# A change to a kernel

A Trainium2 kernel in raw Bass. Each change is traced through the code before it is run; then its result is given, and at the end why.

## The inputs

From the reference program:

~~~python
D_MODEL = 1024
BATCH = 1
SEQ = 1024
DEPTH = 2
N_MIXERS = 3
EPS = 1e-6
NEG_BIG = -1e30
POOL_WINDOWS = (2, 4, 8, 16)
POOL_WIDTH = 2 * D_MODEL
POOL_GROUP = POOL_WIDTH // len(POOL_WINDOWS)
ATT_GROUPS = ((128, 1), (512, 4), (2048, 16))
ATT_HEAD_DIM = 128
ATT_HEADS = D_MODEL // ATT_HEAD_DIM
ATT_WIDTH = ATT_HEADS * ATT_HEAD_DIM
ROPE_DIM = ATT_HEAD_DIM // 4
ROPE_THETA = 500000.0
RET_HEADS = 4
RET_QK_DIM = D_MODEL // RET_HEADS
RET_V_DIM = 2 * D_MODEL // RET_HEADS
RET_QK = RET_HEADS * RET_QK_DIM
RET_V = RET_HEADS * RET_V_DIM
RET_CHUNK = 128
RET_THETA = 10000.0
RET_DECAY_BASE = 5.0
N_POOL_LAYERS = len(range(0, DEPTH, N_MIXERS))
N_ATT_LAYERS = len(range(1, DEPTH, N_MIXERS))
N_RET_LAYERS = len(range(2, DEPTH, N_MIXERS))
kernel_name = "hybrid_pool_dilattn_retention_encoder"
F32 = jnp.float32
_drawn_inputs = setup_inputs
def setup_inputs(seed: int = 0) -> dict:
    key = jax.random.key(seed)
    ks = jax.random.split(key, 20)
    n_g = len(ATT_GROUPS)
    def dense(k, shape, fan_in):
        return jax.random.normal(k, shape, F32) * (fan_in ** -0.5)
    def gain(k, shape):
        return 1.0 + 0.02 * jax.random.normal(k, shape, F32)
    x = jax.random.normal(ks[0], (BATCH, SEQ, D_MODEL), F32)
    pool_norm = gain(ks[1], (N_POOL_LAYERS, D_MODEL))
    pool_w_in = dense(ks[2], (N_POOL_LAYERS, D_MODEL, 2 * POOL_WIDTH), D_MODEL)
    pool_w_group = dense(ks[3], (N_POOL_LAYERS, len(POOL_WINDOWS), POOL_GROUP, POOL_GROUP), POOL_GROUP)
    pool_scale = gain(ks[4], (N_POOL_LAYERS, POOL_WIDTH))
    pool_w_out = dense(ks[5], (N_POOL_LAYERS, POOL_WIDTH, D_MODEL), POOL_WIDTH)
    att_norm = gain(ks[6], (N_ATT_LAYERS, D_MODEL))
    att_w_in = dense(ks[7], (N_ATT_LAYERS, D_MODEL, 3 * n_g * ATT_WIDTH + ATT_WIDTH), D_MODEL)
    att_q_norm = gain(ks[8], (N_ATT_LAYERS, n_g, ATT_HEAD_DIM))
    att_k_norm = gain(ks[9], (N_ATT_LAYERS, n_g, ATT_HEAD_DIM))
    att_w_out = dense(ks[10], (N_ATT_LAYERS, ATT_WIDTH, D_MODEL), ATT_WIDTH)
    ret_norm = gain(ks[11], (N_RET_LAYERS, D_MODEL))
    ret_w_in = dense(ks[12], (N_RET_LAYERS, D_MODEL, 4 * RET_QK + 2 * RET_V), D_MODEL)
    ret_decay = (RET_DECAY_BASE + jnp.arange(RET_HEADS, dtype=F32))[None, None, :] \
        + 0.1 * jax.random.normal(ks[13], (N_RET_LAYERS, 2, RET_HEADS), F32)
    ret_w_out = dense(ks[14], (N_RET_LAYERS, RET_V, D_MODEL), RET_V)
    return {"x": x,
            "pool_norm": pool_norm, "pool_w_in": pool_w_in, "pool_w_group": pool_w_group,
            "pool_scale": pool_scale, "pool_w_out": pool_w_out,
            "att_norm": att_norm, "att_w_in": att_w_in, "att_q_norm": att_q_norm,
            "att_k_norm": att_k_norm, "att_w_out": att_w_out,
            "ret_norm": ret_norm, "ret_w_in": ret_w_in, "ret_decay": ret_decay, "ret_w_out": ret_w_out}
def setup_inputs(seed=0):
    import zlib
    import numpy as np
    out = dict(_drawn_inputs(seed))
    spreads = {}
    factors = {'pool_norm': 3.948,
     'pool_scale': 6.204,
     'att_norm': 8.0,
     'att_q_norm': 8.0,
     'att_k_norm': 8.0}
    for name, (base, spread) in spreads.items():
        noise = np.random.default_rng([zlib.crc32(name.encode()), seed]).standard_normal(out[name].shape)
        drawn = base * np.exp(spread * noise) if base else spread * noise
        out[name] = __import__('jax').numpy.asarray(drawn.astype(out[name].dtype))
    for name, factor in factors.items():
        out[name] = (out[name] * factor).astype(out[name].dtype)
    return out
~~~

## The kernel

This version passes the check below. Parts that the changes do not touch are left out, as marked.

~~~python
from contextlib import ExitStack
import concourse.bass as bass
from concourse import mybir
F32 = mybir.dt.float32
F32R = mybir.dt.float32r
I32 = mybir.dt.int32
ALU = mybir.AluOpType
ACT = mybir.ActivationFunctionType
AX_X = mybir.AxisListType.X
P = 128
EPS = 1e-6
ROPE = 32
SIDE = 64
STRIDE = (1, 4, 8)
WINDOWS = (2, 4, 8, 16)
PAD = 8
def encoder_program(nc, x, pool_norm, pool_w_in, pool_w_group, pool_scale, pool_w_out, att_norm, att_w_in,
                    att_q_norm, att_k_norm, att_w_out, ident_d, mask0_d, mask1_d, mask2_d, cos_d, sin_d,
                    edge_d, out):
    T, D = x.shape[1], x.shape[2]
    TB, KD = T // P, D // P
    PW = pool_w_out.shape[1]
    NG = len(WINDOWS)
    GB = PW // NG // P
    HD = P
    H = D // HD
    NA = len(STRIDE)
    HALF = 4
    SCALE = float(HD) ** -0.5
    TPAD = T + SIDE
    KW = T + 2 * SIDE
    NCHUNK = (H // HALF) * NA
    Q, K, V = range(3)
    PARTS = (K, V, Q)
    x2 = x[0]
# ... lines 36 to 38 left out
    x1_d = nc.dram_tensor("x1_spill", (T, D), F32, kind="Internal").ap()
# ... lines 40 to 46 left out
    unit_of = {}
    def add(key, src, k, n):
        unit_of[key] = len(units)
        units.append((src, k, n))
    for g in range(NG):
        def wout_units(gg, pair):
            for i in range(2):
                add(("O", gg, pair, i), cols(w_out0, 0, D, gg * GB + 2 * pair + i, 1), 1, D)
        def wgroup_unit(pair):
            add(("M", g, pair), cols(pool_w_group[0, g], 256 * pair, 256, 0, GB), GB, 256)
        def win_unit(kind, c):
            add((kind, g, c), cols(w_in0, (g * GB + c) * P + (PW if kind == "G" else 0), P, 0, KD), KD, P)
        win_unit("U", 0)
        if g:
            wout_units(g - 1, 1)
        for c in range(1, GB):
            win_unit("U", c)
# ... lines 64 to 70 left out
    wout_units(NG - 1, 1)
    UNITS0 = len(units)
    for half in range(H // HALF):
        for g in range(NA):
            for part in PARTS:
                base = (g * 3 + part) * D + half * HALF * HD
                for i in range(4):
                    add(("A", half * NA + g, part, i), cols(w_in1, base, HALF * HD, 2 * i, 2), 2, HALF * HD)
    for h in range(H):
        add(("Y", h), cols(w_in1, 3 * NA * D + h * HD, P, 0, KD), KD, P)
    for hf in range(2):
        for i in range(4):
            add(("Z", hf, i), cols(w_out1, hf * 512, 512, 2 * i, 2), 2, 512)
# ... lines 84 to 88 left out
    with ctx:
        def sb(name, shape, dt, stack=ctx):
            return stack.enter_context(nc.sbuf_tensor(name, shape, dt))
# ... lines 92 to 96 left out
        hTh = sb("hTh", [P, KD, TPAD], F32R)
        hTl = sb("hTl", [P, KD, TPAD], F32R)
# ... lines 99 to 101 left out
        edge = sb("edge", [P, NG, 2, 8], F32)
        pscale = sb("pscale", [P, PW // P], F32)
        ss = sb("ss", [P, TB], F32)
        var = sb("var", [P, TB], F32)
        tmp = sb("tmp", [P, TB], F32)
        rstd = sb("rstd", [P, TB], F32)
        with ExitStack() as l0:
# ... lines 109 to 117 stand in the diff
        with ExitStack() as l1:
# ... lines 119 to 131 stand in the diff
                cosb = sb("cosb", [P, NA, TB, ROPE], F32, la)
                sinb = sb("sinb", [P, NA, TB, ROPE], F32, la)
                cosw = sb("cosw", [P, TB, ROPE], F32, la)
                sinw = sb("sinw", [P, TB, ROPE], F32, la)
                wrow = sb("wrow", [P, 2 * NA, ROPE], F32, la)
# ... lines 137 to 148 stand in the diff
                yo = sb("yo", [P, 2, 512], F32, ly)
            with ExitStack() as ly:
                gate = sb("gate", [P, H, T], F32, ly)
                mixed = sb("mixed", [P, H, T], F32, ly)
            fm = uf[0:HALF * TB, NA, 0:NA * P].rearrange("p (g c) -> p g c", g=NA)
            fden = uf[0:HALF * TB, NA + 1, 0:NA * P].rearrange("p (g c) -> p g c", g=NA)
            ftot = uf[0:HALF * TB, NA + 2, 0:P]
            uf2 = gate[:, H - 3:H, :].rearrange("p a (b c) -> p (a b) c", b=2)
        pair = [ctx.enter_context(nc.psum_tensor(f"pair{i}", [P, 1024], F32)) for i in range(4)]
        def bank(i):
            return pair[i // 2][:, 512 * (i % 2):512 * (i % 2) + 512]
        def wview(u, lo):
            src, k, n = units[u]
            t = w0 if u < UNITS0 else w1
            return t[:, slot(u), 1 if lo else 0, :].rearrange("p (k c) -> p k c", k=k)
        xin = [sem(f"xin{i}") for i in range(TB)]
        raw_in = [sem(f"raw_in{i}") for i in range(RAW)]
        w_hi, w_lo, w_used = sem("w_hi"), sem("w_lo"), sem("w_used")
        const_in, zero_set = sem("const_in"), sem("zero_set")
        nw_in = sem("nw_in")
        sq_done, xn_done = sem("sq_done"), sem("xn_done")
        xt_done, hhi_done, hlo_done, hpad_done = sem("xt_done"), sem("hhi_done"), sem("hlo_done"), sem("hpad_done")
        u_done, g_done, m_done, o_done = sem("u_done"), sem("g_done"), sem("m_done"), sem("o_done")
        u_copied, d_ready, dhi_done, diff_done = sem("u_copied"), sem("d_ready"), sem("dhi_done"), sem("diff_done")
        silu_done, z_ready, zhi_done, z_done, o_added = (sem("silu_done"), sem("z_ready"), sem("zhi_done"),
                                                         sem("z_done"), sem("o_added"))
        x1_out = sem("x1_out")
        acon_in, kpad_set, wcol_set = sem("acon_in"), sem("kpad_set"), sem("wcol_set")
        proj_done, qsq_done = sem("proj_done"), sem("qsq_done")
        qn_done, rope_done, qt_done, qkT_done, v_done = (sem("qn_done"), sem("rope_done"), sem("qt_done"),
                                                         sem("qkT_done"), sem("v_done"))
# ... lines 180 to 193 left out
        jobs = []
        for g in range(NG):
            jobs.append(("U", g, 0))
            if g:
                jobs += [("O", g - 1, 1, tb) for tb in range(TB)]
            jobs += [("U", g, c) for c in range(1, GB)]
            jobs += [("G", g, 0), ("M", g, 0), ("G", g, 1), ("M", g, 1), ("G", g, 2)]
            jobs += [("O", g, 0, tb) for tb in range(TB)]
            jobs += [("M", g, 2), ("G", g, 3), ("M", g, 3)]
        jobs += [("O", NG - 1, 1, tb) for tb in range(TB)]
        pair_of = {j: n % 4 for n, j in enumerate(jobs)}
        for n, j in enumerate(jobs[-TB:]):
            pair_of[j] = n % 3
        users = [None] * 4
        before = {}
        for j in jobs:
# ... lines 210 to 212 left out
        def released(job):
            kind, g = job[0], job[1]
            if kind == "U":
# ... lines 216 to 220 left out
            return o_added, 2 * TB * g + TB * job[2] + job[3] + 1
        key_of = {n: key for key, n in unit_of.items()}
        def unit_released(u):
            key = key_of[u]
            kind, g = key[0], key[1]
            if kind == "U":
                return u_done, GB * g + key[2] + 1
# ... lines 228 to 235 left out
            n, i = (3 * g + PARTS.index(key[2]), key[3]) if kind == "A" else (3 * NCHUNK + g, key[2])
# ... lines 237 to 239 left out
        def mask_of(g, b):
            if g == 0:
                return mask0[:, 0 if b == 0 else (2 if b == TB - 1 else 1), :]
            return mask1[:, b % 2, :] if g == 1 else mask2[:, :]
# ... lines 244 to 250 left out
            return [(b - 1) % TB, b] if g == 0 else ([b - b % 2, b - b % 2 + 1] if g == 1 else [b])
        def tokens(t, kd, g, b, part):
            if g == 0:
                s = P * b + (SIDE if part == V else 0)
                return t[:, kd, s:s + P]
            s = b // 2 + 4 * P * (b % 2) if g == 1 else b
# ... lines 257 to 262 stand in the diff
        def attended(t):
            t -= 2
            if 0 <= t < NT and tile_at(t)[1] == Q:
                return TB * (t // (3 * TB)) + t % TB
            return None
        def slots(t):
            a, z = attended(t), attended(t - 1)
            for i in range(4):
                s = 4 * a + i if a is not None else None
                if s is not None:
                    first = 4 * TB * (a // TB)
                    yield s, s - 1 if s > first else None, s - 2 if s > first + 1 else None
                elif z is not None and i < 2:
# ... lines 276 to 281 left out
        v_steps = [t + 1 for t in range(NT // 2, NT) if tile_at(t)[1] == V]
# ... lines 283 to 291 left out
        def _(sp):
            def load_stats(half, groups):
                for g in groups:
                    sp.wait_ge(st_out, 16 * 2 * (NA * half + g + 1))
                    for s, t in enumerate((fm, fden)):
                        if g == 0:
                            sp.dma_start(t[:, g, :], st_d[g, s, HALF * half:HALF * half + HALF].rearrange(
                                "h (t j) -> (h t) j", t=TB)).then_inc(f_in, 16)
                            continue
# ... lines 301 to 310 left out
            def load_outputs(m):
                h, hf = m // 2, m % 2
# ... lines 313 to 316 left out
                elif m < H:
                    sp.wait_ge(o_out, 16 * m)
                elif m == H:
                    for i in range(2):
                        sp.wait_ge(u_out[i], 16 * NCHUNK * TB // 2)
                elif m == H + 1:
# ... lines 323 to 325 left out
                for g in range(NA):
                    r = STRIDE[g]
                    src = u_d[g, h].rearrange("e (r f j) -> e r f j", r=r, f=2)[:, :, hf, :]
                    sp.dma_start(buf[:, g, :].rearrange("p (r j) -> p r j", r=r), src).then_inc(arrived, 16)
            def load_factors(m):
                h, hf = m // 2, m % 2
                buf, arrived, _ = merge_buffer(m)
                sp.dma_start(buf[:, NA:2 * NA, :],
                             f_d[:, h, 512 * hf:512 * hf + 512].unsqueeze(0).to_broadcast([P, NA, 512])).then_inc(arrived, 16)
# ... lines 335 to 337 left out
            def store_merged(m):
                h, hf = m // 2, m % 2
                sp.wait_ge(merged, m + 1)
                sp.dma_start(o_d[h, :, 512 * hf:512 * hf + 512], uf[:, 0, :]).then_inc(o_out, 16)
# ... lines 342 to 345 left out
            for u, (src, k, n) in enumerate(units):
                if u >= RAW:
                    sp.wait_ge(w_lo, u - RAW + 1)
# ... lines 349 to 354 left out
                elif key == ("A", NA, Q, 1):
                    exchange(0)
                elif key == ("A", NA, Q, 3):
                    exchange(1, 2)
                elif key == ("A", NA + 1, V, 3):
                    exchange(3)
                elif key == ("A", NA + 1, Q, 1):
                    exchange(4)
                elif key == ("A", NA + 1, Q, 3):
                    exchange(5, 6)
                elif key == ("A", NA + 2, V, 3):
# ... lines 366 to 368 left out
                elif key == ("Y", 5):
# ... lines 370 to 377 left out
                elif key == ("Y", 6):
                    load_merge(H + 4)
                    load_merge(H + 5)
                elif key == ("Y", 7):
# ... lines 382 to 384 left out
        def _(pool):
            nc.gpsimd.memset(zero[:, :], 0.0).then_inc(zero_set, 1)
            pool.wait_ge(zero_set, 1)
            for u in range(NU):
# ... lines 389 to 392 left out
                elif u < UNITS0 + R1:
                    if u < UNITS0 + 4:
                        pool.wait_ge(m_done, GB * NG)
# ... lines 396 to 402 left out
                nc.gpsimd.tensor_tensor(hi, r, zero[:, 0:1].to_broadcast([P, 1024]), ALU.add).then_inc(w_hi, 1)
                pool.wait_ge(w_hi, u + 1)
                nc.gpsimd.tensor_tensor(lo, r, hi.bitcast(F32), ALU.subtract).then_inc(w_lo, 1)
        @block.tensor
        def _(pe):
            def three(out, lh, ll, rh, rl, first, last):
                nc.tensor.matmul(out, lh, rh, start=first, stop=False)
                nc.tensor.matmul(out, lh, rl, start=False, stop=False)
                return nc.tensor.matmul(out, ll, rh, start=False, stop=last)
            def transpose_x(layer, tb):
                n = layer * TB + tb
                pe.wait_ge(xn_done, n + 1)
                if tb:
                    pe.wait_ge(hlo_done, n)
                elif layer:
                    pe.wait_ge(*released(before["x"]))
                buf = (bufU, bufS)[tb % 2]
# ... lines 420 to 445 stand in the diff
                pr = pair_of[job]
# ... lines 447 to 453 stand in the diff
                    u = unit_of[("M", g, c // 2)]
                    pe.wait_ge(w_lo, u + 1)
                    pe.wait_ge(diff_done, GB * (g + 1))
                    last = features_by_tokens(u, pr, GB, tok(diffh), tok(diffl), P * (c % 2))
                    last.then_inc(m_done, 1)
                else:
                    po, tb = job[2], job[3]
                    us = [unit_of[("O", g, po, i)] for i in range(2)]
                    if tb == 0:
                        pe.wait_ge(w_lo, us[1] + 1)
                        pe.wait_ge(z_done, GB * g + 2 * po + 2)
                    for i in range(2):
                        for hf in range(2):
                            last = three(pair[pr][:, 512 * hf:512 * hf + 512], zh[:, i, P * tb:P * tb + P],
# ... lines 468 to 484 stand in the diff
                        pe.wait_ge(qn_done, qk_number(cc, pp_, bb) + 1)
                if b == 0:
# ... lines 487 to 493 stand in the diff
                elif b == TB - 1:
                    last.then_inc(w_used, 1)
            def transpose_qk(t):
                c, part, b = tile_at(t)
                n = qk_number(c, part, b)
                pe.wait_ge(rope_done, n + 1)
                if n:
                    pe.wait_ge(qkT_done, n)
                for h in range(HALF):
                    last = nc.tensor.transpose(bank(2)[:, P * h:P * h + P], qn[:, n % 2, P * h:P * h + P], ident[:, :])
                last.then_inc(qt_done, 1)
            def scores(n):
# ... lines 506 to 510 left out
                nc.tensor.matmul(bank(5 + n % 2)[:, 0:kn], qT[:, b % 2, h, :], kT[:, h, k0:k0 + kn],
                                 start=True, stop=True).then_inc(s_done, 1)
            def transpose_p(n):
# ... lines 514 to 517 left out
                for i in range(key_cols(c % NA, b)[1] // P):
                    last = nc.tensor.transpose(bank(3 + n % 2)[:, P * i:P * i + P], pp[:, n % 2, P * i:P * i + P],
                                               ident[:, :])
                last.then_inc(ptr_done, 1)
            def values(n):
                c, h, b = block_at(n)
                if b == 0 and h == 0:
                    pe.wait_ge(v_done, TB * (c + 1))
                pe.wait_ge(pt_ready, n + 1)
                if h == 0 and n:
                    pe.wait_ge(u_evac, n // HALF)
                vb = value_blocks(c % NA, b)
                for i, v in enumerate(vb):
# ... lines 531 to 538 stand in the diff
                    if s is not None:
                        scores(s)
                    if tp is not None:
                        transpose_p(tp)
                    if pv is not None:
                        values(pv)
                if attended(t) is None and attended(t - 1) is not None:
                    pe.wait_ge(qkT_done, qk_number(*tile_at(min(t - 2, NT - 1))) + 1)
                    nc.tensor.transpose(bank(2)[0:2 * HALF * TB, 0:P],
                                        stat[:, :, :, :].rearrange("p s h b -> p (s h b)"),
                                        ident[:, :]).then_inc(stT_done, 1)
                    pe.wait_ge(st_evac, attended(t - 1) // TB + 1)
                if 1 <= t <= NT and tile_at(t - 1)[1] != V:
                    transpose_qk(t - 1)
            for h in range(H):
                u = unit_of[("Y", h)]
                pe.wait_ge(w_lo, u + 1)
                if h == 3:
                    pe.wait_ge(u_evac, NCHUNK * TB)
                elif h > 3:
                    pe.wait_ge(ysilu_done, h - 3)
                last = features_by_tokens(u, h % 4, KD, tok(hTh), tok(hTl))
                last.then_inc(yg_done, 1)
            for hf in range(2):
                for tb in range(TB):
                    n = hf * TB + tb
                    if tb == 0:
                        pe.wait_ge(w_lo, unit_of[("Z", hf, 3)] + 1)
# ... lines 567 to 572 left out
                    for i in range(4):
                        u = unit_of[("Z", hf, i)]
                        for k in range(2):
# ... lines 576 to 578 left out
                            last = three(bank(n % 2), yh[:, hh, P * tb:P * tb + P], yl[:, hh, P * tb:P * tb + P],
                                         wview(u, False)[:, k, :], wview(u, True)[:, k, :], hh == 0, hh == H - 1)
                        if tb == TB - 1 and i < 3:
                            last.then_inc(w_used, 1)
                    last.then_inc(z1_done, 1)
        @block.vector
        def _(dve):
# ... lines 586 to 597 left out
            def add_out(g, po, tbs=range(TB)):
                for tb in tbs:
                    n = 2 * TB * g + TB * po + tb
                    dve.wait_ge(o_done, n + 1)
                    nc.vector.tensor_tensor(xs[:, tb, :], pair[pair_of[("O", g, po, tb)]][:, :], xs[:, tb, :],
                                            ALU.add).then_inc(o_added, 1)
            def norm_x(layer):
                def lows(tb):
                    n = layer * TB + tb
                    dve.wait_ge(hhi_done, n + 1)
                    nc.vector.tensor_tensor(hTl[:, :, P * tb:P * tb + P],
                                            pair[3][:, :].rearrange("p (k c) -> p k c", k=KD),
                                            hTh[:, :, P * tb:P * tb + P].bitcast(F32), ALU.subtract).then_inc(hlo_done, 1)
                for tb in range(TB):
                    n = layer * TB + tb
                    if layer:
                        add_out(NG - 1, 1, (tb,))
                    if tb == 0:
                        dve.wait_ge(nw_in, 16 * (layer + 1))
                    dve.wait_ge(sq_done, n + 1)
                    c = slice(tb, tb + 1)
                    link(nc.vector.tensor_scalar(var[:, c], ss[:, c], 1.0 / D, EPS, ALU.mult, ALU.add))
                    inverse_root(var[:, c], tmp[:, c], rstd[:, c])
                    buf = (bufU, bufS)[tb % 2]
                    nc.vector.scalar_tensor_tensor(out=buf[:, 0:D], in0=xs[:, tb, :], scalar=rstd[:, c],
                                                   in1=bufG[:, :], op0=ALU.mult, op1=ALU.mult).then_inc(xn_done, 1)
# ... lines 624 to 626 left out
                if layer == 1:
                    dve.wait_ge(hlo_done, TB + 1)
                    nc.vector.tensor_copy(hTl[:, :, T:TPAD], hTl[:, :, 0:SIDE].bitcast(F32)).then_inc(hpad_done, 1)
            norm_x(0)
            dve.wait_ge(const_in, 16 * 3)
            def pool_block(g, c):
# ... lines 633 to 647 left out
                nc.vector.scalar_tensor_tensor(out=mid, in0=mid, scalar=1.0 / w, in1=pair[pair_of[("U", g, c)]][:, :],
# ... lines 649 to 655 left out
            def z_block(g, c):
# ... lines 657 to 659 left out
                nc.vector.scalar_tensor_tensor(out=bufG[:, :], in0=pair[pair_of[("M", g, c)]][:, :],
# ... lines 661 to 668 left out
            for g in range(NG):
                pool_block(g, 0)
                if g:
                    add_out(g - 1, 1)
                for c in range(1, GB):
                    pool_block(g, c)
                z_block(g, 0)
                z_block(g, 1)
                add_out(g, 0)
                z_block(g, 2)
                z_block(g, 3)
# ... lines 680 to 685 stand in the diff
            def fold(g, part):
                i = NA * (part == K) + g
                hr = ROPE // 2
                w = wrow[:, i, :].unsqueeze(1)
                nc.vector.tensor_tensor(cosw[:, :, :], cosb[:, g, :, :], w.to_broadcast([P, TB, ROPE]), ALU.mult)
                nc.vector.tensor_tensor(sinw[:, :, 0:hr], sinb[:, g, :, 0:hr],
                                        w[:, :, hr:].to_broadcast([P, TB, hr]), ALU.mult)
                link(nc.vector.tensor_tensor(sinw[:, :, hr:], sinb[:, g, :, hr:],
                                             w[:, :, 0:hr].to_broadcast([P, TB, hr]), ALU.mult))
            def norm_scale(t):
                n = qk_number(*tile_at(t))
                x4 = qn[:, n % 2, :].rearrange("p (h e) -> p h e", h=HALF)
                dve.wait_ge(qsq_done, n + 1)
                link(nc.vector.tensor_reduce(qss[:, :], x4, AX_X, ALU.add))
                link(nc.vector.tensor_scalar(qvar[:, :], qss[:, :], 1.0 / HD, EPS, ALU.mult, ALU.add))
                inverse_root(qvar[:, :], qtmp[:, :], qrstd[:, :])
# ... lines 702 to 708 stand in the diff
            def rotate(t):
                n, b = qk_number(*tile_at(t)), t % TB
                x4 = qn[:, n % 2, :].rearrange("p (h e) -> p h e", h=HALF)
                hr = ROPE // 2
                cw, sw = cosw[:, b, :].unsqueeze(1), sinw[:, b, :].unsqueeze(1)
                nc.vector.tensor_tensor(ropeA[:, :, :], x4[:, :, 0:ROPE], cw.to_broadcast([P, HALF, ROPE]), ALU.mult)
                nc.vector.tensor_tensor(ropeB[:, :, 0:hr], x4[:, :, hr:ROPE],
                                        sw[:, :, 0:hr].to_broadcast([P, HALF, hr]), ALU.mult)
                link(nc.vector.tensor_tensor(ropeB[:, :, hr:], x4[:, :, 0:hr],
                                             sw[:, :, hr:].to_broadcast([P, HALF, hr]), ALU.mult))
                nc.vector.tensor_tensor(x4[:, :, 0:ROPE], ropeA[:, :, :], ropeB[:, :, :], ALU.add).then_inc(rope_done, 1)
            def row_max(n):
# ... lines 721 to 727 left out
                nc.vector.tensor_tensor_reduce(pp[:, n % 2, 0:kn], bank(5 + n % 2)[:, 0:kn], mask_of(c % NA, b), -SCALE,
                                               3e38, ALU.add, ALU.min, stat[:, 0, h, b:b + 1]).then_inc(masked, 1)
            def take_pt(n):
# ... lines 731 to 735 left out
                nc.vector.tensor_copy(pt[:, n % 2, 0:kn], bank(3 + n % 2)[:, 0:kn]).then_inc(pt_ready, 1)
# ... lines 737 to 742 left out
            def factors(half):
# ... lines 744 to 756 left out
                for g in range(NA):
                    last = nc.vector.tensor_tensor(natural(fden[:, g, :], g), grouped(fm, g), natural(ftot, g),
                                                   ALU.mult)
                last.then_inc(f_ready, 1)
            def merge(m):
# ... lines 762 to 771 left out
                h, hf = m // 2, m % 2
                out = uf[:, 0, :] if m < H else mixed[:, h, 512 * hf:512 * hf + 512]
                link(nc.vector.tensor_tensor(buf[:, NA, :], buf[:, NA, :], buf[:, NA + 1, :], ALU.add))
                nc.vector.tensor_tensor(out, buf[:, NA, :], buf[:, NA + 2, :], ALU.add).then_inc(merged, 1)
            for t in range(NT + 3):
                c, part, b = tile_at(t - 1) if 1 <= t <= NT else (0, V, 1)
                stages = []
                if part != V:
                    if b == 0:
                        fold(c % NA, part)
                    stages = [norm_scale, norm_apply, rotate]
                for i, (s, tp, pv) in enumerate(slots(t)):
                    if s is not None:
                        row_max(s)
                    if tp is not None:
# ... lines 787 to 798 left out
            for h in range(H):
# ... lines 800 to 808 left out
                for hf in range(2):
                    half_ = slice(512 * hf, 512 * hf + 512)
                    nc.vector.tensor_tensor(yo[:, hf, :], mixed[:, h, half_], gate[:, h, half_],
                                            ALU.mult).then_inc(y_ready, 1)
                for hf in range(2):
                    half_ = slice(512 * hf, 512 * hf + 512)
                    dve.wait_ge(yhi_done, 2 * h + hf + 1)
                    nc.vector.tensor_tensor(yl[:, h, half_], yo[:, hf, :], yh[:, h, half_].bitcast(F32),
                                            ALU.subtract).then_inc(y_done, 1)
            for n in range(2 * TB):
                dve.wait_ge(x1_in[n % 3], 16 * (n // 3 + 1))
                dve.wait_ge(z1_done, n + 1)
                s = n % 3
                nc.vector.tensor_tensor(uf[:, s, :], bank(n % 2), uf[:, s, :], ALU.add).then_inc(out_ready, 1)
# ... lines 823 to 836 stand in the diff
                    act.wait_ge(xt_done, n + 1)
                    nc.scalar.activation(hTh[:, :, P * tb:P * tb + P],
                                         pair[3][:, :].rearrange("p (k c) -> p k c", k=KD),
                                         ACT.Copy).then_inc(hhi_done, 1)
                for tb in range(TB):
                    n = layer * TB + tb
                    if layer == 0:
                        act.wait_ge(xin[tb], 16)
# ... lines 845 to 850 stand in the diff
                    nc.scalar.activation(buf[:, 0:D], xs[:, tb, :], ACT.Square,
                                         accum_out=ss[:, tb:tb + 1]).then_inc(sq_done, 1)
                    if tb >= 1:
                        highs(tb - 1)
                highs(TB - 1)
                if layer == 1:
                    act.wait_ge(hhi_done, TB + 1)
                    nc.scalar.activation(hTh[:, :, T:TPAD], hTh[:, :, 0:SIDE].bitcast(F32),
                                         ACT.Copy).then_inc(hpad_done, 1)
            norm_x(0)
            for g in range(NG):
                for c in range(GB):
                    n = GB * g + c
                    act.wait_ge(u_done, n + 1)
# ... lines 865 to 868 left out
                    nc.scalar.activation(bufU[:, PAD:PAD + T], pair[pair_of[("U", g, c)]][:, :],
                                         ACT.Copy).then_inc(u_copied, 1)
# ... lines 871 to 874 left out
                    nc.scalar.activation(diffh[:, c, :], fin[:, PAD:PAD + T], ACT.Copy).then_inc(dhi_done, 1)
                for c in range(GB):
                    n = GB * g + c
                    act.wait_ge(g_done, n + 1)
                    if n == 0:
                        act.wait_ge(xn_done, TB)
                    else:
                        act.wait_ge(z_done, n)
                    nc.scalar.activation(bufG[:, :], pair[pair_of[("G", g, c)]][:, :], ACT.Silu).then_inc(silu_done, 1)
                    act.wait_ge(z_ready, n + 1)
                    if n >= 2:
                        act.wait_ge(o_done, 2 * TB * ((n - 2) // GB) + TB * ((n - 2) % GB // 2) + TB)
                    nc.scalar.activation(zh[:, c % 2, :], bufG[:, :], ACT.Copy).then_inc(zhi_done, 1)
# ... lines 888 to 906 stand in the diff
            def square(t):
                n = qk_number(*tile_at(t))
# ... lines 909 to 915 stand in the diff
                act.wait_ge(qt_done, n + 1)
                if part == Q:
                    if n >= 2 and TB * c + b >= 2:
                        act.wait_ge(s_done, HALF * (TB * c + b - 1))
                    dst = qT[:, b % 2, :, :]
                else:
                    if b == 0 and c:
                        act.wait_ge(s_done, HALF * TB * c)
                    dst = kT[:, :, SIDE + P * b:SIDE + P * b + P]
                i = NA * (part == K) + c % NA
                nc.scalar.activation(dst, bank(2).rearrange("p (h t) -> p h t", h=HALF), ACT.Copy,
                                     scale=wcol[:, i:i + 1]).then_inc(qkT_done, 1)
            def take_v(t):
                c, part, b = tile_at(t)
# ... lines 930 to 936 stand in the diff
                act.wait_ge(masked, n + 1)
                nc.scalar.activation(pp[:, n % 2, 0:kn], pp[:, n % 2, 0:kn], ACT.Exp, bias=stat[:, 0, h, b:b + 1],
                                     scale=-1.0, accum_out=stat[:, 1, h, b:b + 1]).then_inc(p_done, 1)
            def take_u(a):
                c, b = a // TB, a % TB
                act.wait_ge(pv_done, HALF * (a + 1))
                if a >= 2:
                    act.wait_ge(u_out[a % 2], 16 * (a // 2))
                nc.scalar.activation(uo[:, a % 2, :, :], bank(7).rearrange("p (h t) -> p h t", h=HALF),
                                     ACT.Copy).then_inc(u_evac, 1)
                act.wait_ge(u_evac, a + 1)
                h0 = HALF * (c // NA)
                act.dma_start(u_d[c % NA, h0:h0 + HALF, :, P * b:P * b + P].rearrange("h e t -> e h t"),
                              uo[:, a % 2, :, :]).then_inc(u_out[a % 2], 16)
            def take_stat(c):
# ... lines 952 to 954 left out
                nc.scalar.activation(statT[:, :], bank(2)[0:2 * HALF * TB, 0:P], ACT.Copy).then_inc(st_evac, 1)
                act.wait_ge(st_evac, c + 1)
                half, g = c // NA, c % NA
                for s in range(2):
                    act.dma_start(st_d[g, s, HALF * half:HALF * half + HALF].rearrange("h (b q) -> (h b) q", q=P),
                                  statT[s * HALF * TB:(s + 1) * HALF * TB, :]).then_inc(st_out, 16)
# ... lines 961 to 963 left out
            for t in range(NT + 3):
                if 2 <= t <= NT + 1 and tile_at(t - 2)[1] != V:
                    take_qk(t - 2)
                part = tile_at(t - 1)[1] if 1 <= t <= NT else None
                if part == V:
                    take_v(t - 1)
                elif part is not None:
                    square(t - 1)
                z = attended(t - 1)
                for i, (s, tp, pv) in enumerate(slots(t)):
                    if i == 2 and z is not None:
                        take_u(z)
                    if s is not None:
                        exps(s)
                if attended(t) is None and z is not None:
# ... lines 979 to 992 left out
            def tile(t, n):
                hf, tb = n // TB, n % TB
                return t[P * tb:P * tb + P, 512 * hf:512 * hf + 512]
            for h in range(H):
# ... lines 997 to 1001 left out
                nc.scalar.activation(gate[:, h, :], pair[h % 4][:, :], ACT.Silu).then_inc(ysilu_done, 1)
                for hf in range(2):
                    act.wait_ge(y_ready, 2 * h + hf + 1)
                    nc.scalar.activation(yh[:, h, 512 * hf:512 * hf + 512], yo[:, hf, :], ACT.Copy).then_inc(yhi_done, 1)
# ... lines 1006 to 1013 left out
_INS = ["x", "pool_norm", "pool_w_in", "pool_w_group", "pool_scale", "pool_w_out", "att_norm", "att_w_in",
        "att_q_norm", "att_k_norm", "att_w_out"]
def shape_constants(T):
# ... lines 1017 to 1025 left out
    half = ROPE // 2
    f32 = np.float32
    inv = (f32(1.0) / (f32(500000.0) ** (np.arange(half, dtype=f32) * f32(2.0) / f32(ROPE)))).astype(f32)
# ... lines 1029 to 1031 left out
    for g, w in enumerate(WINDOWS):
        for i, t in enumerate(list(range(8)) + list(range(T - 8, T))):
# ... lines 1034 to 1037 left out
    return {"ident": ident, "mask0": masks[0], "mask1": masks[1], "mask2": masks[2],
# ... lines 1039 to 1056 left out
~~~

## The check

Each version is built for the chip and then run in the instruction-level simulator with its race detector on. The run must end, and the outputs must be finite and agree with the reference within bounds. A version can fail by a data race, a semaphore race, a deadlock, NaN or inf, wrong values, a read of memory that it has not written, or a refusal by the build. The simulator fills memory that was never written with NaN and refuses most reads of bytes that still belong to an earlier tile.

## Change 1, to the kernel above

~~~diff
--- before.py
+++ after.py
@@ -109,9 +109,9 @@
             diff = sb("diff", [P, 2, GB, T], F32R, l0)
             diffh, diffl = diff[:, 0], diff[:, 1]
             w0 = sb("w0", [P, R0, 2, 1024], F32R, l0)
-            xs = sb("xs", [P, TB, D], F32, l0)
             zh = sb("zh", [P, 2, T], F32R, l0)
             zl = sb("zl", [P, 2, T], F32R, l0)
+            xs = sb("xs", [P, TB, D], F32, l0)
             bufU = sb("bufU", [P, T + 2 * PAD], F32, l0)
             bufS = sb("bufS", [P, T + 2 * PAD], F32, l0)
             bufG = sb("bufG", [P, T], F32, l0)
@@ -119,13 +119,7 @@
             w1 = sb("w1", [P, R1, 2, 1024], F32R, l1)
             uf = sb("uf", [P, 6, 512], F32, l1)
             with ExitStack() as la:
-                qT = sb("qT", [P, 2, HALF, P], F32, la)
-                kT = sb("kT", [P, HALF, KW], F32, la)
-                vv = sb("vv", [P, TB, HALF * HD], F32, la)
-                uo = sb("uo", [P, 2, HALF, P], F32, la)
                 qn = sb("qn", [P, 2, HALF * HD], F32, la)
-                pp = sb("pp", [P, 2, 256], F32, la)
-                pt = sb("pt", [P, 2, 256], F32, la)
                 mask0 = sb("mask0", [P, 3, 256], F32, la)
                 mask1 = sb("mask1", [P, 2, 256], F32, la)
                 mask2 = sb("mask2", [P, P], F32, la)
@@ -137,12 +131,18 @@
                 wcol = sb("wcol", [P, 2 * NA], F32, la)
                 ropeA = sb("ropeA", [P, HALF, ROPE], F32, la)
                 ropeB = sb("ropeB", [P, HALF, ROPE], F32, la)
-                stat = sb("stat", [P, 2, HALF, TB], F32, la)
-                statT = sb("statT", [2 * HALF * TB, P], F32, la)
                 qss = sb("qss", [P, HALF], F32, la)
                 qvar = sb("qvar", [P, HALF], F32, la)
                 qtmp = sb("qtmp", [P, HALF], F32, la)
                 qrstd = sb("qrstd", [P, HALF], F32, la)
+                qT = sb("qT", [P, 2, HALF, P], F32, la)
+                kT = sb("kT", [P, HALF, KW], F32, la)
+                vv = sb("vv", [P, TB, HALF * HD], F32, la)
+                uo = sb("uo", [P, 2, HALF, P], F32, la)
+                pp = sb("pp", [P, 2, 256], F32, la)
+                pt = sb("pt", [P, 2, 256], F32, la)
+                stat = sb("stat", [P, 2, HALF, TB], F32, la)
+                statT = sb("statT", [2 * HALF * TB, P], F32, la)
             with ExitStack() as ly:
                 yh = sb("yh", [P, H, T], F32R, ly)
                 yl = sb("yl", [P, H, T], F32R, ly)
@@ -257,6 +257,13 @@
             return t[:, kd, s:s + STRIDE[g] * (P - 1) + 1:STRIDE[g]]
         def tile_at(t):
             return t // (3 * TB), PARTS[t // TB % 3], t % TB
+        AHEAD = (0, 1, 3, 4, 5)
+        def tile_bank(t):
+            return bank(AHEAD[t] if t < len(AHEAD) else t % 2)
+        def bank_before(t):
+            if t < len(AHEAD):
+                return None
+            return t % 2 if t < len(AHEAD) + 2 else t - 2
         def qk_number(c, part, b):
             return 2 * TB * c + (TB if part == Q else 0) + b
         NT = NCHUNK * 3 * TB
@@ -420,26 +427,37 @@
                 for kd in range(KD):
                     last = nc.tensor.transpose(pair[3][:, kd * P:kd * P + P], buf[:, kd * P:kd * P + P], ident[:, :])
                 last.then_inc(xt_done, 1)
-            def features_by_tokens(u, pr, kdn, rh, rl, col=0, halves=(0, 1), kds=None):
+            def features_by_tokens(u, pr, kdn, rh, rl, col=0):
                 wh, wl = wview(u, False), wview(u, True)
-                for kd in kds or range(kdn):
-                    for hf in halves:
+                for kd in range(kdn):
+                    for hf in range(2):
                         last = three(pair[pr][:, 512 * hf:512 * hf + 512], wh[:, kd, col:col + P],
                                      wl[:, kd, col:col + P], rh(kd, hf), rl(kd, hf), kd == 0, kd == kdn - 1)
                 return last
             def tok(t):
                 return lambda kd, hf: t[:, kd, 512 * hf:512 * hf + 512]
             pe.wait_ge(const_in, 16 * 3)
-            for tb in range(5):
-                transpose_x(0, tb)
-            pe.wait_ge(w_lo, 1)
-            features_by_tokens(0, 0, KD, tok(hTh), tok(hTl), halves=(0,), kds=range(0, 4))
-            transpose_x(0, 5)
-            features_by_tokens(0, 0, KD, tok(hTh), tok(hTl), halves=(0,), kds=range(4, KD))
-            transpose_x(0, 6)
-            transpose_x(0, 7)
-            pe.wait_ge(hlo_done, TB)
+            transpose_x(0, 0)
+            transpose_x(0, 1)
+            for q in range(4):
+                quarter = slice(256 * q, 256 * q + 256)
+                for c in range(3):
+                    if c == 0:
+                        pe.wait_ge(hlo_done, 2 * q + 2)
+                    if q == 0:
+                        pe.wait_ge(w_lo, c + 1)
+                    wh, wl = wview(unit_of[("U", 0, c)], False), wview(unit_of[("U", 0, c)], True)
+                    for kd in range(KD):
+                        last = three(pair[c][:, quarter], wh[:, kd, :], wl[:, kd, :], hTh[:, kd, quarter],
+                                     hTl[:, kd, quarter], kd == 0, kd == KD - 1)
+                    if q == 3:
+                        last.then_inc(u_done, 1)
+                    elif c < 2:
+                        transpose_x(0, 2 * q + 2 + c)
+            X_AFTER = (3, 4, 6, 7)
             for n, job in enumerate(jobs):
+                if n < 3:
+                    continue
                 if before[job]:
                     pe.wait_ge(*released(before[job]))
                 kind, g = job[0], job[1]
@@ -447,7 +465,7 @@
                 if kind in "UG":
                     u = unit_of[job]
                     pe.wait_ge(w_lo, u + 1)
-                    last = features_by_tokens(u, pr, KD, tok(hTh), tok(hTl), halves=(0, 1) if n else (1,))
+                    last = features_by_tokens(u, pr, KD, tok(hTh), tok(hTl))
                     last.then_inc(u_done if kind == "U" else g_done, 1)
                 elif kind == "M":
                     c = job[2]
@@ -468,17 +486,15 @@
                                          zl[:, i, P * tb:P * tb + P], wview(us[i], False)[:, 0, 512 * hf:512 * hf + 512],
                                          wview(us[i], True)[:, 0, 512 * hf:512 * hf + 512], i == 0, i == 1)
                     last.then_inc(o_done, 1)
-                    if n >= len(jobs) - TB + 4:
-                        transpose_x(1, n - len(jobs) + TB - 4)
-            for tb in range(4, TB):
-                transpose_x(1, tb)
-            pe.wait_ge(hpad_done, 2)
-            pe.wait_ge(hlo_done, 2 * TB)
+                    if (g, po) == (NG - 1, 1) and tb in X_AFTER:
+                        transpose_x(1, X_AFTER.index(tb))
             def project(t, i):
                 c, part, b = tile_at(t)
                 u = unit_of[("A", c, part, i)]
-                if i == 0 and t >= 2:
-                    cc, pp_, bb = tile_at(t - 2)
+                if i == 0 and t == TB:
+                    pe.wait_ge(hpad_done, 2)
+                if i == 0 and bank_before(t) is not None:
+                    cc, pp_, bb = tile_at(bank_before(t))
                     if pp_ == V:
                         pe.wait_ge(v_done, TB * cc + bb + 1)
                     else:
@@ -487,7 +503,7 @@
                     pe.wait_ge(w_lo, u + 1)
                 for k in range(2):
                     kd = 2 * i + k
-                    last = three(bank(t % 2), tokens(hTh, kd, c % NA, b, part), tokens(hTl, kd, c % NA, b, part),
+                    last = three(tile_bank(t), tokens(hTh, kd, c % NA, b, part), tokens(hTl, kd, c % NA, b, part),
                                  wview(u, False)[:, k, :], wview(u, True)[:, k, :], kd == 0, kd == KD - 1)
                 if i == 3:
                     last.then_inc(proj_done, 1)
@@ -531,8 +547,17 @@
                     last = nc.tensor.matmul(bank(7)[:, P * h:P * h + P], vv[:, v, HD * h:HD * h + HD],
                                             pt[:, n % 2, P * i:P * i + P], start=(i == 0), stop=(i == len(vb) - 1))
                 last.then_inc(pv_done, 1)
-            pe.wait_ge(o_added, 2 * TB * NG)
-            for t in range(NT + 3):
+            for t in range(TB):
+                if t < 2:
+                    pe.wait_ge(o_added, 2 * TB * NG)
+                pe.wait_ge(hlo_done, TB + t + 1)
+                for i in range(4):
+                    project(t, i)
+                if t < 4:
+                    transpose_x(1, 4 + t)
+                for n in {4: (0, 1), 5: (2, 3), 6: (4, 5), 7: (6,)}.get(t, ()):
+                    transpose_qk(n)
+            for t in range(TB, NT + 3):
                 for i, (s, tp, pv) in enumerate(slots(t)):
                     if t < NT:
                         project(t, i)
@@ -680,6 +705,7 @@
             norm_x(1)
             dve.wait_ge(x1_out, 16 * TB)
             dve.wait_ge(acon_in, 16 * 9)
+            dve.wait_ge(xn_done, 2 * TB)
             nc.vector.memset(kT[:, :, 0:SIDE], 0.0).then_inc(kpad_set, 1)
             nc.vector.memset(kT[:, :, SIDE + T:], 0.0).then_inc(kpad_set, 1)
             nc.vector.memset(wcol[0:ROPE, :], 1.0).then_inc(wcol_set, 1)
@@ -702,7 +728,7 @@
             def norm_apply(t):
                 n = qk_number(*tile_at(t))
                 x4 = qn[:, n % 2, :].rearrange("p (h e) -> p h e", h=HALF)
-                nc.vector.tensor_tensor(x4, bank(t % 2).rearrange("p (h e) -> p h e", h=HALF),
+                nc.vector.tensor_tensor(x4, tile_bank(t).rearrange("p (h e) -> p h e", h=HALF),
                                         qrstd[:, :].unsqueeze(2).to_broadcast([P, HALF, HD]),
                                         ALU.mult).then_inc(qn_done, 1)
                 dve.wait_ge(qn_done, n + 1)
@@ -823,14 +849,27 @@
         @block.scalar
         def _(act):
             steps = [0]
-            for tb in range(TB):
-                act.dma_start(xs[:, tb, :], x2[P * tb:P * tb + P, :]).then_inc(xin[tb], 16)
+            act.dma_start(xs[:, 0, :], x2[0:P, :]).then_inc(xin[0], 16)
             act.dma_start(bufG[:, :], pool_norm[0:1, :].to_broadcast([P, D])).then_inc(nw_in, 16)
             act.dma_start(ident[:, :], ident_d).then_inc(const_in, 16)
+            for tb in range(1, TB):
+                act.dma_start(xs[:, tb, :], x2[P * tb:P * tb + P, :]).then_inc(xin[tb], 16)
             act.dma_start(pscale[:, :], pool_scale[0].rearrange("(c p) -> p c", p=P),
                           allow_slow_non_contiguous=True).then_inc(const_in, 16)
             act.dma_start(edge[:, :, :, :].rearrange("p g a b -> p (g a b)"),
                           edge_d.to_broadcast([P, NG * 16])).then_inc(const_in, 16)
+            def load_tables():
+                act.dma_start(cosb[:, :, :, :], cos_d.rearrange("g (b p) e -> p g b e", p=P)).then_inc(acon_in, 16)
+                act.dma_start(sinb[:, :, :, :], sin_d.rearrange("g (b p) e -> p g b e", p=P)).then_inc(acon_in, 16)
+                wr = wrow[:, :, :].rearrange("p (k g) e -> p k g e", k=2)
+                wc = wcol[ROPE:P, :].rearrange("p (k g) -> p k g", k=2)
+                for k, w in enumerate((att_q_norm, att_k_norm)):
+                    act.dma_start(wr[:, k], w[0:1, :, 0:ROPE].to_broadcast([P, NA, ROPE])).then_inc(acon_in, 16)
+                    act.dma_start(wc[:, k], w[0, :, ROPE:HD].rearrange("g e -> e g"),
+                                  allow_slow_non_contiguous=True).then_inc(acon_in, 16)
+                act.dma_start(mask0[:, :, :], mask0_d.rearrange("m p c -> p m c")).then_inc(acon_in, 16)
+                act.dma_start(mask1[:, :, :], mask1_d.rearrange("m p c -> p m c")).then_inc(acon_in, 16)
+                act.dma_start(mask2[:, :], mask2_d).then_inc(acon_in, 16)
             def norm_x(layer):
                 def highs(tb):
                     n = layer * TB + tb
@@ -845,6 +884,8 @@
                     else:
                         act.wait_ge(o_added, 2 * TB * NG - TB + tb + 1)
                         act.dma_start(x1_d[P * tb:P * tb + P, :], xs[:, tb, :]).then_inc(x1_out, 16)
+                        if tb == TB - 1:
+                            load_tables()
                     if tb >= 2:
                         act.wait_ge(xt_done, n - 1)
                     buf = (bufU, bufS)[tb % 2]
@@ -888,19 +929,7 @@
             act.wait_ge(z_done, GB * NG)
             act.dma_start(bufG[:, :], att_norm[0:1, :].to_broadcast([P, D])).then_inc(nw_in, 16)
             norm_x(1)
-            act.wait_ge(hlo_done, 2 * TB)
             act.wait_ge(x1_out, 16 * TB)
-            act.dma_start(mask0[:, :, :], mask0_d.rearrange("m p c -> p m c")).then_inc(acon_in, 16)
-            act.dma_start(mask1[:, :, :], mask1_d.rearrange("m p c -> p m c")).then_inc(acon_in, 16)
-            act.dma_start(mask2[:, :], mask2_d).then_inc(acon_in, 16)
-            act.dma_start(cosb[:, :, :, :], cos_d.rearrange("g (b p) e -> p g b e", p=P)).then_inc(acon_in, 16)
-            act.dma_start(sinb[:, :, :, :], sin_d.rearrange("g (b p) e -> p g b e", p=P)).then_inc(acon_in, 16)
-            wr = wrow[:, :, :].rearrange("p (k g) e -> p k g e", k=2)
-            wc = wcol[ROPE:P, :].rearrange("p (k g) -> p k g", k=2)
-            for k, w in enumerate((att_q_norm, att_k_norm)):
-                act.dma_start(wr[:, k], w[0:1, :, 0:ROPE].to_broadcast([P, NA, ROPE])).then_inc(acon_in, 16)
-                act.dma_start(wc[:, k], w[0, :, ROPE:HD].rearrange("g e -> e g"),
-                              allow_slow_non_contiguous=True).then_inc(acon_in, 16)
             act.wait_ge(acon_in, 16 * 9)
             act.wait_ge(wcol_set, 1)
             act.wait_ge(kpad_set, 2)
@@ -909,7 +938,7 @@
                 act.wait_ge(proj_done, t + 1)
                 if n >= 2:
                     act.wait_ge(qt_done, n - 1)
-                nc.scalar.activation(qn[:, n % 2, :], bank(t % 2), ACT.Square).then_inc(qsq_done, 1)
+                nc.scalar.activation(qn[:, n % 2, :], tile_bank(t), ACT.Square).then_inc(qsq_done, 1)
             def take_qk(t):
                 c, part, b = tile_at(t)
                 n = qk_number(c, part, b)
@@ -930,7 +959,7 @@
                 act.wait_ge(proj_done, t + 1)
                 if b == 0 and c:
                     act.wait_ge(pv_done, HALF * TB * c)
-                nc.scalar.activation(vv[:, b, :], bank(t % 2), ACT.Copy).then_inc(v_done, 1)
+                nc.scalar.activation(vv[:, b, :], tile_bank(t), ACT.Copy).then_inc(v_done, 1)
             def exps(n):
                 c, h, b = block_at(n)
                 kn = key_cols(c % NA, b)[1]
~~~

### Trace

1. Hunks in order:
 - `l0`: `xs` moves behind `zh`, `zl`.
 - `la`: `qT`, `kT`, `vv`, `uo`, `pp`, `pt` move behind the table buffers, and `stat`, `statT` move behind `qrstd`.
 - New `AHEAD`, `tile_bank`, `bank_before`: banks 0, 1, 3, 4, 5 for tiles 0 to 4.
 - PE layer 0: the first three U jobs in four 256-column quarters on pairs 0 to 2, with `transpose_x(0, ..)` on pair 3 between them; jobs 0 to 2 skipped in the loop.
 - PE end of layer 0: `X_AFTER = (3, 4, 6, 7)` places four layer-1 transposes; the other four and the `hpad_done`/`hlo_done` waits leave.
 - `project`: `hpad_done` at t == TB, `bank_before` wait, `tile_bank` output.
 - PE layer 1: new loop for t in 0..7 with `o_added`, `hlo_done`, project, `transpose_x(1, 4 + t)`, `transpose_qk`.
 - DVE: extra `xn_done` wait; `norm_apply` reads `tile_bank`.
 - ACT: load order, `load_tables`, the later `hlo_done` wait removed, `square` and `take_v` read `tile_bank`.

2. Numbers: T = 1024, TB = 8, KD = 8, NG = 4, PW = 2048, GB = 4. `o_added` gets 8 per `add_out`, two per g, so `2 * TB * NG` = 64 is the total, met only by the very last addition, `add_out(3, 1, (7,))`.

3. Layer 0 prologue, columns and semaphores. Quarter q needs token blocks 2q and 2q+1, and c == 0 waits `hlo_done` for 2q + 2. Transposes 0 and 1 precede q = 0; q = 0 issues 2 and 3, q = 1 issues 4 and 5, q = 2 issues 6 and 7; q = 3 waits 8. `w_lo` is waited to 1, 2, 3, and units 0 to 2 are U c = 0, 1, 2, because for g = 0 nothing is added between `win_unit("U", 0)` and the c loop. `u_done` rises once for each c at q = 3, three in all, as the skipped jobs would have given.

4. Do two quarters in one bank damage each other? For c = 0, q = 0 fills columns 0..255 of bank 0 and finishes its kd loop before q = 1 starts with `start=(kd == 0)`. The Trainium skill (PSUM) states that a `first_mm` clears the bits of the whole bank and quadrants, not the data. The first quarter is already complete, so its sums stay. The groups are never open together. This closes. Pairs 0, 1, 2 match `n % 4` for n = 0, 1, 2, and pair 3 holds the transposes.

5. Can layer 0 hang? q = 1 waits `hlo_done` 4. ACT writes the square of tb only after `xt_done` n - 1, that is transpose tb - 2. Getting the low parts of block 3 needs transposes up to 3, issued in q = 0; with a lag of one block in DVE (the printed `highs(tb - 1)` on ACT has that lag) it needs the square of tb = 4, which needs transpose 2. All are issued earlier. This closes as far as printed; the call lines of `lows` are left out.

6. End of layer 0. The last eight O jobs use pairs 0, 1, 2, 0, 1, 2, 0, 1. Job tb waits for the addition of tb - 3. Transpose 0 follows job 3, transpose 1 follows job 4, transpose 2 follows job 6, transpose 3 follows job 7.
 - Job 5 needs `add_out` of tb = 2, in DVE iteration 2, behind at most `lows(0)`: transpose 0 is issued.
 - Job 6 needs the addition of 3, behind `lows(1)` at most: transpose 1 is issued after job 4.
 - Job 7 needs the addition of 4, behind `lows(2)` at most, and transpose 2 is issued after job 6.
 All eight jobs and transposes 0 to 3 therefore issue.

7. Next on PE comes the new loop, t = 0: `if t < 2: pe.wait_ge(o_added, 2 * TB * NG)`, that is 64, before `project(0, ..)` and before `transpose_x(1, 4 + t)`. Question: can DVE make the 64th addition while transpose 4 has not been issued? DVE's iteration tb runs `add_out(NG - 1, 1, (tb,))` first, then `dve.wait_ge(sq_done, n + 1)`. So the addition of tb = 7 stands behind the wait of iteration 6: n = 14, `sq_done` >= 15.

8. `sq_done` 15 is ACT's square of tb = 6. ACT in iteration 5 issues the square, then `highs(4)`, whose first line is `act.wait_ge(xt_done, n + 1)` with n = 12, so `xt_done` >= 13. The square of iteration 6 is also guarded by `if tb >= 2: act.wait_ge(xt_done, n - 1)`, which is 13. `xt_done` counts 8 for layer 0 and then one per layer-1 transpose; transposes 0 to 3 give 12. The 13th is `transpose_x(1, 4)`.

9. The cycle then reads: PE waits `o_added` 64; the 64th comes from DVE iteration 7; DVE iteration 6 waits `sq_done` 15; ACT waits `xt_done` 13; that increment is on PE behind the `o_added` wait. At the stop, `xt_done` is 12 and `o_added` is 62 or 63, according to where the omitted `lows` call stands. Could anything else raise `o_added` or `xt_done`? The printed increments are `add_out` and `transpose_x` alone, and both counts come out exact at these totals. The removed code issued transposes 4 to 7 before its `o_added` 64 wait, which is the order that avoided this. The finding holds on every schedule: it needs only the program order of three engines.

10. Do the omitted lines matter? The `lows` lines (624 to 626) can only add waits to DVE; the cycle in step 9 does not use them. `before` affects only the O jobs, already assumed issued.

11. Remaining places, briefly. Bank reuse: tile 5 in bank 1 follows tile 1, tile 6 in bank 0 follows tile 0, tile 7 in bank 1 follows tile 5, tile 8 follows tile 6; `bank_before` returns 1, 0, 5, 6. This closes. `transpose_qk` 0 and 1 after project 4, 2 and 3 after project 5: `square(5)` needs `qt_done` 4, given before project 7's wait for `qn_done` 6. This closes too.

12. Layout: `xs` and `zh`/`zl` swap, so `w1` may reach different l0 buffers. The waits for its slots (lines 396 to 402) and `R1` are left out, so an earlier race there cannot be decided. `load_tables` stands in ACT iteration 7, which is never reached.

13. Weighing: the wait cycle at the start of layer 1 is certain from printed lines; a race through the moved `zh`/`zl` is only possible. The forecast is a deadlock, with PE at `o_added` 64, ACT at `xt_done` 13 and DVE at `sq_done` 15 or just before.

Verdict before the run: it deadlocks (chance of passing: 3 in 100).

### Result

The version deadlocked.

~~~text
DeadlockException: Deadlock detected!
simulate(): machine quiescent with 20 timeline(s) still parked — deadlock:
  core 0 I-12097: parked on SemWait { wait: SyncWait { sync_type: semaphore, id: 119, ant_name: Some("hhi_done"), wait_mode: sem_ge_imm, wait_value: Some(13), wait_reg: None }, receive_overhead_ns: 7 }
  core 0 I-17025: parked on SemWait { wait: SyncWait { sync_type: semaphore, id: 118, ant_name: Some("xt_done"), wait_mode: sem_ge_imm, wait_value: Some(13), wait_reg: None }, receive_overhead_ns: 8 }
  core 0 I-179: parked on SemWait { wait: SyncWait { sync_type: semaphore, id: 111, ant_name: Some("w_lo"), wait_mode: sem_ge_imm, wait_value: Some(63), wait_reg: None }, receive_overhead_ns: 0 }
[cut]
~~~

## Trying a fix

Step 9 found this cycle. I-17025's `xt_done` 13 is `highs(4)`; I-12097's `hhi_done` 13 is `lows(4)`, before the 63rd addition. Transposes 4 and 5 must precede the 63 and 64 waits; bank 0 needs only 63. I-179's `w_lo` 63 is downstream.

~~~diff
--- before.py
+++ after.py
@@ -549,11 +549,11 @@
                 last.then_inc(pv_done, 1)
             for t in range(TB):
+                if t < 4:
+                    transpose_x(1, 4 + t)
                 if t < 2:
-                    pe.wait_ge(o_added, 2 * TB * NG)
+                    pe.wait_ge(o_added, 2 * TB * NG - 1 + t)
                 pe.wait_ge(hlo_done, TB + t + 1)
                 for i in range(4):
                     project(t, i)
-                if t < 4:
-                    transpose_x(1, 4 + t)
                 for n in {4: (0, 1), 5: (2, 3), 6: (4, 5), 7: (6,)}.get(t, ()):
                     transpose_qk(n)
~~~

Transpose 4 frees `lows(4)` and the 63rd addition, the last on pair 0, so tile 0 may take bank 0. Transpose 5 frees `lows(5)` and the 64th before tile 1, which covers pair 1 for tile 2. Transposes 6 and 7 follow in turn. The remaining risk is a hidden race: `load_tables` or early `w1` slots may overlap live `xs`, `zh` or `zl`, since `R0`, `R1` and slot waits are left out. A pass is likely. Chance of passing: 84 in 100.

The patched version passed the check.

The run confirms that issuing transposes 4 and 5 before the 63 and 64 waits breaks the cycle, and no hidden race showed; a chip was not tried. The patch cures the fault. All of the change's moves stay; it gives up only projecting tiles 0 to 3 ahead of transposes 4 to 7. Tile 1 needs only 63 for bank 1, but its 64 wait serves tile 2. That `w_lo` 63 is downstream rests on left-out pool waits.

## Why change 1 failed

The rule comes from the code: each engine runs its own program in order, and a wait is met only by increments of its semaphore. The removed code issued transposes 4 to 7 before the `o_added` wait, and that order protected these lines.

A chip would be harmed too: the Trainium skill (Debugging Trainium Hangs) lists an unsatisfiable set of semaphore waits as a cause of hangs. Not run there.

The trace in hindsight. The forecast was right, and steps 7 to 9 decided it. One remark is false, though nothing rests on it: step 10 says that `before` affects only the O jobs, but the loop consults `before[job]` for every job from the fourth on, and `transpose_x(1, 0)` waits on `released(before["x"])`. Step 9 left "`o_added` is 62 or 63" open: the message rules out 63, because the left-out call lines of `lows` stand after the `sq_done` wait of their iteration and `sq_done` can reach only 14. With the lag of one block that step 5 assumed, the count is 62 and DVE stopped in iteration 5, the "just before" of step 13. Steps 5, 6 and 10 rested on those left-out lines, and so does the exact count here. The race left open in step 12 was not reported, and the patched version leaves that layout alone, so its passing run settles it for the simulator only.

To carry over. When work on one engine is moved behind a wait for another engine's increment, count how far that other engine's loop can run on the work already issued. Here four transposes allowed at most six of the eight additions.
